# A change to a kernel

A Trainium2 kernel in raw Bass. Each change is traced through the code before it is run; then its result is given, and at the end why.

## The inputs

From the reference program:

~~~python
D_MODEL = 1024
BATCH = 1
SEQ = 256
DEPTH = 2
N_GMLP_GROUPS = 8
GMLP_GROUP_DIM = 64
GMLP_WIDTH = N_GMLP_GROUPS * GMLP_GROUP_DIM
CHUNK = 128
N_SB_HEADS = 8
SB_HEAD_DIM = 64
SB_WIDTH = N_SB_HEADS * SB_HEAD_DIM
SB_BLOCK = 128
EVEN_IN_WIDTH = 2 * GMLP_WIDTH + 3 * SB_WIDTH
EVEN_MIX_WIDTH = GMLP_WIDTH + SB_WIDTH
CONV_WIDTH = D_MODEL
CONV_K = 3
N_GROUPS = 4
EXPERTS_PER_GROUP = 8
N_EXPERTS = N_GROUPS * EXPERTS_PER_GROUP
EXPERT_TOP_K = 2
EXPERT_FF = 512
EPS = 1e-6
N_EVEN = (DEPTH + 1) // 2
N_ODD = DEPTH // 2
kernel_name = "hybrid_gmlp_stickbreak_shortconv_hmoe"
_drawn_inputs = setup_inputs
def setup_inputs(seed: int = 0) -> dict:
    key = jax.random.key(seed)
    ks = jax.random.split(key, 18)
    f32 = jnp.float32
    nrm = lambda k, shape, scale: jax.random.normal(k, shape, f32) * scale
    return {
        "x": jax.random.normal(ks[0], (BATCH, SEQ, D_MODEL), f32),
        "even_w_in": nrm(ks[1], (N_EVEN, D_MODEL, EVEN_IN_WIDTH), D_MODEL ** -0.5),
        "even_w_out": nrm(ks[2], (N_EVEN, EVEN_MIX_WIDTH, D_MODEL), EVEN_MIX_WIDTH ** -0.5),
        "gmlp_w_s": nrm(ks[3], (N_EVEN, N_GMLP_GROUPS, CHUNK, CHUNK), CHUNK ** -0.5),
        "gmlp_b_s": 1.0 + nrm(ks[4], (N_EVEN, N_GMLP_GROUPS, CHUNK), 0.1),
        "gmlp_v_gain": 1.0 + nrm(ks[5], (N_EVEN, N_GMLP_GROUPS, GMLP_GROUP_DIM), 0.05),
        "odd_w_in": nrm(ks[6], (N_ODD, D_MODEL, 3 * CONV_WIDTH), D_MODEL ** -0.5),
        "odd_conv_w": nrm(ks[7], (N_ODD, CONV_K, CONV_WIDTH), CONV_K ** -0.5),
        "odd_w_out": nrm(ks[8], (N_ODD, CONV_WIDTH, D_MODEL), CONV_WIDTH ** -0.5),
        "norm_mix": 1.0 + nrm(ks[9], (DEPTH, D_MODEL), 0.05),
        "norm_ffn": 1.0 + nrm(ks[10], (DEPTH, D_MODEL), 0.05),
        "router_group": nrm(ks[11], (DEPTH, D_MODEL, N_GROUPS), D_MODEL ** -0.5),
        "router_expert": nrm(ks[12], (DEPTH, N_GROUPS, D_MODEL, EXPERTS_PER_GROUP), D_MODEL ** -0.5),
        "w_gate": nrm(ks[13], (DEPTH, N_EXPERTS, D_MODEL, EXPERT_FF), D_MODEL ** -0.5),
        "w_up": nrm(ks[14], (DEPTH, N_EXPERTS, D_MODEL, EXPERT_FF), D_MODEL ** -0.5),
        "w_down": nrm(ks[15], (DEPTH, N_EXPERTS, EXPERT_FF, D_MODEL), EXPERT_FF ** -0.5),
        "norm_final": 1.0 + nrm(ks[16], (D_MODEL,), 0.05),
    }
def setup_inputs(seed=0):
    import zlib
    import numpy as np
    out = dict(_drawn_inputs(seed))
    spreads = {}
    factors = {}
    for name, (base, spread) in spreads.items():
        noise = np.random.default_rng([zlib.crc32(name.encode()), seed]).standard_normal(out[name].shape)
        drawn = base * np.exp(spread * noise) if base else spread * noise
        out[name] = __import__('jax').numpy.asarray(drawn.astype(out[name].dtype))
    for name, factor in factors.items():
        out[name] = (out[name] * factor).astype(out[name].dtype)
    return out
~~~

## The kernel

This version passes the check below. Parts that the changes do not touch are left out, as marked.

~~~python
# ... lines 1 to 4 stand in the diff
I32 = mybir.dt.int32
ALU = mybir.AluOpType
ACT = mybir.ActivationFunctionType
AX_X = mybir.AxisListType.X
P = 128
D = 1024
S = 256
TT = S // P
K = D // P
HD = 64
NH = 8
W1 = NH * HD
G = 4
# ... lines 18 to 25 stand in the diff
LINEAR = 40.0
RING = 9
SLOT = 4096
TRI = 3
# ... lines 30 to 38 stand in the diff
L_GAIN = L_MOE[1] + 3 * NE
def trunk(nc, x_in, even_w_in, even_w_out, gmlp_w_s, gmlp_b_s, gmlp_v_gain, odd_w_in, odd_conv_w,
          odd_w_out, norm_mix, norm_ffn, router_group, router_expert, w_gate, w_up, w_down,
          norm_final, out):
    with ExitStack() as ctx:
        def sb(name, cols, dt=F32, rows=P):
            return ctx.enter_context(nc.sbuf_tensor(name, [rows, cols], dt))
        def sem(name):
            return ctx.enter_context(nc.semaphore(name))
        ring = sb("ring", RING * SLOT)
        x = sb("x", TT * D)[:, :].rearrange("p (t d) -> p t d", t=TT)
        hn_flat = sb("hn", TT * D)
        hn = hn_flat[:, :].rearrange("p (t k q) -> p t k q", t=TT, k=K)
# ... lines 52 to 57 left out
        xb = scr[:, :]
# ... lines 59 to 64 left out
        ws = m[:, 2048:3072].rearrange("p (g s) -> p g s", g=NH)
        bs = m[:, 3072:3584].rearrange("p (j t) -> p j t", j=4)
        cbuf = m[:, 0:1024].rearrange("p (j t) -> p j t", j=4)
# ... lines 68 to 87 stand in the diff
        eq = temp(TT * NE).rearrange("p (t e) -> p t e", t=TT)
        oh1 = temp(TT * NE).rearrange("p (t e) -> p t e", t=TT)
        oh2 = temp(TT * NE).rearrange("p (t e) -> p t e", t=TT)
        chosen = temp(TT * NE).rearrange("p (t e) -> p t e", t=TT)
# ... lines 92 to 101 stand in the diff
        rows = sb("rows", P, rows=28)
        colsT = sb("colsT", 28)
        rgraw = sb("rgraw", 2 * K * G)[:, :].rearrange("p (l k g) -> p l k g", l=2, k=K)
        reraw = sb("reraw", 2 * K * NE)[:, :].rearrange("p (l g k e) -> p l g k e", l=2, g=G, k=K)
        rw = sb("rw", 2 * K * (G + NE))[:, :].rearrange("p (l k e) -> p l k e", l=2, k=K)
        ssq = sb("ssq", TT)
        rstd = sb("rstd", TT)
        ssv = sb("ssv", TT * NH)
# ... lines 110 to 118 stand in the diff
        x_loaded = [sem(f"x_loaded{t}") for t in range(TT)]
        smalls_loaded = [sem(f"smalls_loaded{i}") for i in range(7)]
# ... lines 121 to 126 stand in the diff
        std_ready, rstd_ready = sem("std_ready"), sem("rstd_ready")
        hn_dve, hn_act = sem("hn_dve"), sem("hn_act")
        turned, hT_dve, hT_act = sem("turned"), sem("hT_dve"), sem("hT_act")
        q_ready, q_taken = sem("q_ready"), sem("q_taken")
        k_ready, k_taken = sem("k_ready"), sem("k_taken")
        vv_ready, vv_taken = sem("vv_ready"), sem("vv_taken")
        v_ready, v_gelu = sem("v_ready"), sem("v_gelu")
        u_ready, u_gelu = sem("u_ready"), sem("u_gelu")
        ssv_ready, stdv_ready, vn_ready = sem("ssv_ready"), sem("stdv_ready"), sem("vn_ready")
        z_ready, clip_ready, ln_ready, sp_ready = sem("z_ready"), sem("clip_ready"), sem("ln_ready"), sem("sp_ready")
        s_ready, low_ready, a_ready = sem("s_ready"), sem("low_ready"), sem("a_ready")
        av_ready, av_taken = sem("av_ready"), sem("av_taken")
        ws_turned, ws_ready = sem("ws_turned"), sem("ws_ready")
        gate_ready, gate_taken = sem("gate_ready"), sem("gate_taken")
        o_ready = sem("o_ready")
        pc_ready, pc_taken = sem("pc_ready"), sem("pc_taken")
        ph_ready, y_made = sem("ph_ready"), sem("y_made")
        pb_ready, zc_ready = sem("pb_ready"), sem("zc_ready")
        logits_ready, exps_ready, exp2_ready, d_ready = sem("logits_ready"), sem("exps_ready"), sem("exp2_ready"), sem("d_ready")
        gsub_ready, chosen_ready, rank_ready, extra_ready = sem("gsub_ready"), sem("chosen_ready"), sem("rank_ready"), sem("extra_ready")
        sel_ready, gathered, xg_ready = sem("sel_ready"), sem("gathered"), sem("xg_ready")
        wsel_ready, cmb_turned, cmb_ready = sem("wsel_ready"), sem("cmb_turned"), sem("cmb_ready")
# ... lines 149 to 155 stand in the diff
            return ring[:, (n % RING) * SLOT:(n % RING + 1) * SLOT]
        def wide(n):
            return slot(n).rearrange("p (k f) -> p k f", k=K)
        def tall(n):
# ... lines 160 to 165 stand in the diff
            return e + ((NE + 1) * l + 2)
        def after_chunk(l, T, q):
            return T * CHUNKS + (CHUNKS * TRIS * l + q + 1)
        @block.sync
        def _(sp):
            def used_up(n):
                for l in range(2):
                    if L_MOE[l] <= n < L_MOE[l] + 3 * NE:
                        e, mat = divmod(n - L_MOE[l], 3)
                        return (gate_used, gu_ready, y_ready)[mat], after(l, e)
                if n < L_MOE[0]:
                    return ((q_ready, 2), (k_ready, 2), (vv_ready, 2), (v_ready, 2), (u_ready, 2),
                            (out_half, 1), (o_ready, TT))[n - L_EVEN]
                return ((pc_ready, 2), (ph_ready, 2), (pb_ready, 2), (pc_ready, 4), (ph_ready, 4), (pb_ready, 4),
                        (out_half, 2), (o_ready, 3 * TT))[n - L_ODD]
            def load(n, src, dst):
                sp.dma_start(dst, src).then_inc(landed[n % RING], 16)
            def fill(n, src, dst):
                if n >= RING:
                    sp.wait_ge(*used_up(n - RING))
                load(n, src, dst)
            def cols(w, c):
# ... lines 188 to 190 left out
            def expert(l, b, i):
                e = b * TRI + i
                for mat, (w, used) in enumerate(((w_gate, gate_used), (w_up, gu_ready), (w_down, y_ready))):
                    n = L_MOE[l] + 3 * i + mat
                    src = w[l, e].rearrange("(j p) d -> p j d", p=P) if mat == 2 else \
                        w[l, e].rearrange("(p k) f -> p k f", k=K)
                    dst = tall(n) if mat == 2 else wide(n)
                    if isinstance(b, int):
                        fill(n + b * RING, src, dst)
                    else:
                        sp.wait_ge(used, after(l, e - TRI))
                        load(n, src, dst)
            def experts(l):
                for i in range(TRI):
                    expert(l, 0, i)
                with sp.Fori(1, TURNS) as b:
                    for i in range(TRI):
                        expert(l, b, i)
                for i in range(REST):
# ... lines 210 to 231 stand in the diff
            for n, c in enumerate((2, 4, 0, 3, 5, 1)):
                fill(L_ODD + n, cols(odd_w_in[0], c), wide(L_ODD + n))
            for r in range(2):
                fill(L_ODD + 6 + r, outrows(odd_w_out[0], r), tall(L_ODD + 6 + r))
            experts(1)
            fill(L_GAIN, norm_final.partition_broadcast(P), slot(L_GAIN)[:, 0:D])
            for t in range(TT):
                sp.wait_ge(final_ready, t + 1)
                sp.dma_start(out[0, t * P:(t + 1) * P, :], fin[:, t, :]).then_inc(out_stored, 16)
            sp.wait_ge(out_stored, 16 * TT)
        @block.gpsimd
        def _(pool):
            steps = [0]
            def link(ins):
                steps[0] += 1
                ins.then_inc(pool_step, 1)
                pool.wait_ge(pool_step, steps[0])
# ... lines 249 to 258 left out
            pool.memset(diag[:, :], 0.0)
            link(pool.memset(cw[:, :], 0.0))
            ramp(ident, 0, -1, 1, ALU.not_equal, 1.0)
            ramp(below, 0, 1, -1, ALU.is_gt, 0.0)
# ... lines 263 to 280 stand in the diff
            def link(ins):
# ... lines 282 to 296 stand in the diff
                    if n == 0:
                        act.wait_ge(x_loaded[t], 16)
                    else:
                        act.wait_ge(x_ready, TT * (n - 1) + t + 1)
# ... lines 301 to 304 left out
                act.activation(ssq[:, :], ssq[:, :], ACT.Sqrt, bias=eps[:, 0:1], scale=1.0 / D).then_inc(std_ready, 1)
            def norm(n):
                squares(n)
                act.wait_ge(rstd_ready, n + 1)
                act.activation(hn[:, 1].rearrange("p k q -> p q k"), x[:, 1, :].rearrange("p (q k) -> p q k", k=K),
                               ACT.Copy, scale=rstd[:, 1:2]).then_inc(hn_act, 1)
                if n == 0:
                    act.wait_ge(smalls_loaded[0], 16)
                    act.wait_ge(smalls_loaded[1], 16)
                for j in (1, 3):
                    act.wait_ge(turned, 4 * n + j + 1)
# ... lines 316 to 320 left out
            def even():
# ... lines 322 to 334 left out
                def weights(h0):
                    for h in range(h0, h0 + 4):
# ... lines 337 to 339 left out
                        act.activation(att[h % 4][:, P:2 * P], bank[h % 4][:, P:2 * P], ACT.Exp).then_inc(a_ready, 1)
                logs(0)
                weights(0)
                for t in range(TT):
                    act.wait_ge(v_ready, t + 1)
                    act.activation(v[:, t, :], bank[6 + t][:, :], ACT.Gelu).then_inc(v_gelu, 1)
# ... lines 346 to 349 left out
                for a in range(2):
                    src = gmlp_b_s[0].rearrange("(j a) t -> a j t", a=2)[a]
                    act.dma_start(bs[64 * a:64 * a + 64], src.partition_broadcast(HD)).then_inc(bs_loaded, 16)
# ... lines 353 to 358 left out
            def odd():
                for s in range(2):
                    if s:
                        act.wait_ge(y_made, 2)
                    for j in range(2):
                        act.wait_ge(pc_ready, 2 * s + j + 1)
                        act.activation(cbuf[:, 2 * j:2 * j + 2, :], bank[j][:, :].rearrange("p (j t) -> p j t", j=2),
# ... lines 366 to 378 stand in the diff
                act.wait_ge(d_ready, l + 1)
                act.activation(e2, e2, ACT.Exp).then_inc(exp2_ready, 1)
                with act.Fori(0, TURNS) as b:
                    for i in range(TRI):
                        expert(l, b * TRI + i)
                for i in range(REST):
# ... lines 385 to 404 stand in the diff
            moe(0)
            norm(2)
            odd()
# ... lines 408 to 411 left out
        def _(dve):
            steps = [0]
            def link(ins):
                steps[0] += 1
                ins.then_inc(dve_step, 1)
                dve.wait_ge(dve_step, steps[0])
# ... lines 418 to 427 stand in the diff
                dve.wait_ge(rstd_ready, n + 1)
            def norm(n):
                if n:
                    update(n)
                inverse(n)
                dve.tensor_scalar(hn[:, 0].rearrange("p k q -> p q k"), x[:, 0, :].rearrange("p (q k) -> p q k", k=K),
                                  rstd[:, 0:1], None, ALU.mult).then_inc(hn_dve, 1)
                if n == 0:
                    dve.wait_ge(smalls_loaded[0], 16)
                    dve.wait_ge(smalls_loaded[1], 16)
                for j in (0, 2):
                    dve.wait_ge(turned, 4 * n + j + 1)
                    dve.tensor_tensor(hT[:, 2 * j:2 * j + 2, :], bank[4 + j][:, :].rearrange("p (k t) -> p k t", k=2),
                                      gains[:, n, 2 * j:2 * j + 2].unsqueeze(2).to_broadcast([P, 2, S]),
                                      ALU.mult).then_inc(hT_dve, 1)
            def even():
                dve.wait_ge(cols_turned, 1)
                dve.tensor_copy(colsT[:, :], bank[0][:, 0:28]).then_inc(cols_ready, 1)
                for j in range(2):
                    dve.wait_ge(k_ready, j + 1)
                    dve.tensor_copy(kT[:, 2 * j:2 * j + 2, :],
                                    bank[6 + j][:, :].rearrange("p (j t) -> p j t", j=2)).then_inc(k_taken, 1)
# ... lines 450 to 507 left out
            def odd():
                link(dve.memset(ybuf[:, :, 0:PAD], 0.0))
                for s in range(2):
# ... lines 511 to 516 left out
                    for tap in range(CONV):
                        for j in range(4):
                            w = colsT[:, tap * K + 4 * s + j:tap * K + 4 * s + j + 1]
                            src = ybuf[:, j, tap:tap + S]
# ... lines 521 to 531 left out
            def pick(dst, logits, top, scores, best, n):
                link(dve.tensor_reduce(top, logits, AX_X, ALU.max))
                link(dve.tensor_tensor(scores, logits, top.unsqueeze(2).to_broadcast([P, TT, n]), ALU.is_equal))
                ranks = rank32[:, 0:n].unsqueeze(1).to_broadcast([P, TT, n])
# ... lines 536 to 538 left out
            def route(l):
# ... lines 540 to 544 left out
                dve.sem_inc(gsub_ready, 1)
# ... lines 546 to 553 left out
                dve.tensor_tensor(e2, m2, m1, ALU.subtract).then_inc(d_ready, 1)
                dve.tensor_tensor(chosen, oh1, oh2, ALU.add).then_inc(chosen_ready, 1)
# ... lines 556 to 565 left out
                pos3 = pos[:, :].rearrange("p (t e) -> p t e", t=TT)[:, :, 0:NE]
                link(dve.tensor_tensor(cw3, oh1, oh2, ALU.add))
                dve.wait_ge(rank_ready, l + 1)
                link(dve.scalar_tensor_tensor(out=ml, in0=bank[5][:, 0:TT * NE].rearrange("p (t e) -> p t e", t=TT),
# ... lines 570 to 580 stand in the diff
            def select(l, T):
# ... lines 582 to 595 stand in the diff
                    dve.wait_ge(gathered, after_chunk(l, T, q))
                    b = (BA, BB)[q % 2]
                    dve.tensor_tensor(xg[:, KC * q:KC * (q + 1), :],
                                      b[:, 0:KC * TRI * CAP].rearrange("p (k c) -> p k c", k=KC),
                                      gains[:, 2 * l + 1, KC * q:KC * (q + 1)].unsqueeze(2).to_broadcast([P, KC, TRI * CAP]),
                                      ALU.mult).then_inc(xg_ready, 1)
            def expert(l, T, i, last_turn=False, last=False):
                e = T * TRI + i
                if i == 0 and not last_turn:
# ... lines 605 to 611 stand in the diff
                    dve.wait_ge(cmb_turned, after(l, e))
                    weigh(l, e + 1)
            def moe(l):
                dve.memset(cmb, 0.0).then_inc(cmb_ready, 1)
                dve.memset(yy, 0.0).then_inc(yy_ready, 1)
# ... lines 617 to 621 left out
                with dve.Fori(0, TURNS) as b:
                    for i in range(TRI):
                        expert(l, b, i)
# ... lines 625 to 656 stand in the diff
            norm(0)
            even()
            norm(1)
# ... lines 660 to 667 left out
            for t in range(TT):
                dve.scalar_tensor_tensor(out=fin[:, t, :], in0=x[:, t, :], scalar=rstd[:, t:t + 1],
                                         in1=slot(L_GAIN)[:, 0:D], op0=ALU.mult, op1=ALU.mult).then_inc(final_ready, 1)
        @block.tensor
        def _(pe):
            def norm(n):
                pe.wait_ge(hn_dve, n + 1)
                pe.wait_ge(hn_act, n + 1)
                for j in range(4):
# ... lines 677 to 680 left out
                    last.then_inc(turned, 1)
# ... lines 682 to 714 left out
            def even():
# ... lines 716 to 718 left out
                def scores(h):
# ... lines 720 to 722 left out
                    pe.matmul(b[:, S:S + P], kT[r, c, P:S], qT[r, c, P:S], start=False, stop=False,
                              skip_group_check=True).then_inc(z_ready, 1)
                def suffixes(h):
# ... lines 726 to 729 left out
                    pe.matmul(b[:, S:S + P], nlin[:, :], a[:, S:S + P], start=False, stop=True,
                              skip_group_check=True).then_inc(s_ready, 1)
                def values(h0, b):
                    for h in range(h0, h0 + 4):
# ... lines 734 to 738 left out
                        last = pe.matmul(o[:, P:S], vv[:, 1, w], a[:, S:S + P], start=False, stop=True,
                                         skip_group_check=True)
# ... lines 741 to 777 left out
            def odd():
# ... lines 779 to 786 left out
                    if s:
                        pe.wait_ge(zc_ready, 2)
                    channels(L + 3 * s + 2, (4, 5), pb_ready)
# ... lines 790 to 813 stand in the diff
            def turn_wsel():
                for t in range(TT):
# ... lines 816 to 824 stand in the diff
                    if q >= 2:
                        pe.wait_ge(xg_ready, after_chunk(l, T, q - 2))
                    b = (BA, BB)[q % 2]
# ... lines 828 to 831 left out
                    last.then_inc(gathered, 1)
            def expert(l, T, i):
                e = T * TRI + i
# ... lines 835 to 841 stand in the diff
                scatter()
                pe.wait_ge(wsel_ready, after(l, e))
                turn_wsel().then_inc(cmb_turned, 1)
# ... lines 845 to 859 stand in the diff
                                         rw[:, l, k, :], start=k == 0, stop=k == K - 1)
                last.then_inc(logits_ready, 1)
                pe.wait_ge(cmb_ready, after_z(l, -1))
                pe.wait_ge(yy_ready, after_z(l, -1))
# ... lines 864 to 873 left out
                pe.wait_ge(xg_ready, after_chunk(l, 0, CHUNKS - 1))
                with pe.Fori(0, TURNS) as T:
                    for i in range(TRI):
                        expert(l, T, i)
                for i in range(REST):
                    expert(l, TURNS, i)
                pe.wait_ge(yy_ready, after_z(l, NE - 1))
                pe.wait_ge(cmb_ready, after_z(l, NE - 1))
# ... lines 882 to 914 stand in the diff
            pe.transpose(bank[0][:, 0:28], rows[:, :], ident[0:28, 0:28]).then_inc(cols_turned, 1)
            norm(0)
# ... lines 917 to 940 left out
~~~

## The check

Each version is built for the chip and then run in the instruction-level simulator with its race detector on. The run must end, and the outputs must be finite and agree with the reference within bounds. A version can fail by a data race, a semaphore race, a deadlock, NaN or inf, wrong values, a read of memory that it has not written, or a refusal by the build. The simulator fills memory that was never written with NaN and refuses most reads of bytes that still belong to an earlier tile.

## Change 1, to the kernel above

~~~diff
--- before.py
+++ after.py
@@ -1,4 +1,4 @@
-from contextlib import ExitStack
+from contextlib import ExitStack, contextmanager
 import concourse.bass as bass
 from concourse import mybir
 F32 = mybir.dt.float32
@@ -18,8 +18,10 @@
 EG = 8
 NE = G * EG
 FF = 512
-FH = FF // 2
-CAP = 64
+CAP = 32
+NP = P // CAP
+FP = FF // NP
+DP = D // NP
 CONV = 3
 EPS = 1e-6
 BIG = 1e30
@@ -30,9 +32,10 @@
 TURNS = (NE - 1) // TRI
 REST = NE - TURNS * TRI
 TRIS = TURNS + 1
-CHUNKS = 4
+CHUNKS = 2
 KC = K // CHUNKS
-MAX_EXTRA = (S - 1) // CAP
+MAX_MORE = (S - 1) // CAP
+MAX_TOTAL = 2 * S // CAP
 L_EVEN = 0
 L_MOE = [7, 7 + 3 * NE + 8]
 L_ODD = 7 + 3 * NE
@@ -68,20 +71,20 @@
         PAD = CONV - 1
         ybuf = m[:, 1024:1024 + 4 * (S + PAD)].rearrange("p (j t) -> p j t", j=4)
         cv = m[:, 2080:3104].rearrange("p (j t) -> p j t", j=4)
-        xg = m[:, 0:1536].rearrange("p (k c) -> p k c", k=K)
-        sel = m[:, 1536:1920].rearrange("p (t c) -> p t c", t=TT)
-        wsel = m[:, 1920:2176].rearrange("p (t c) -> p t c", t=TT)
-        cmb = m[:, 2176:2432]
-        sg = m[:, 2432:2688]
-        hh = m[:, 2688:2944]
-        hhT = m[:, 2944:3200].rearrange("p (c s) -> p c s", c=2)
-        yy = m[:, 3200:3712]
-        tmp_at = [3712]
+        used_m = [0]
         def temp(cols):
-            at = tmp_at[0]
-            tmp_at[0] += cols
-            assert tmp_at[0] <= 5120
+            at = used_m[0]
+            used_m[0] += cols
+            assert used_m[0] <= 5120
             return m[:, at:at + cols]
+        xg = temp(K * TRI * CAP).rearrange("p (k c) -> p k c", k=K)
+        sel = temp(TT * TRI * CAP).rearrange("p (t c) -> p t c", t=TT)
+        wsel = temp(TT * P).rearrange("p (t c) -> p t c", t=TT)
+        cmb = temp(TT * P)
+        sg = temp(FP)
+        hh = temp(FP)
+        hhT = temp(P)
+        yy = temp(DP)
         lg = temp(TT * (G + NE)).rearrange("p (t e) -> p t e", t=TT)
         ml = temp(TT * NE).rearrange("p (t e) -> p t e", t=TT)
         ml2 = temp(TT * NE).rearrange("p (t e) -> p t e", t=TT)
@@ -92,10 +95,13 @@
         gs = temp(TT * G).rearrange("p (t g) -> p t g", t=TT)
         geq = temp(TT * G).rearrange("p (t g) -> p t g", t=TT)
         (gmax, gsum, gidx, m1, m2, i1, e2, den, wt1, wt2) = (temp(TT) for _ in range(10))
-        cnt = temp(NE)
-        over = temp(MAX_EXTRA + 2)
-        ident, below, upto, nlin, ones, nones, diag, slots = (sb(n, P) for n in (
-            "ident", "below", "upto", "nlin", "ones", "nones", "diag", "slots"))
+        over = temp(NE * MAX_MORE).rearrange("p (e r) -> p e r", e=NE)
+        more = temp(NE)
+        HALO = NE // 2
+        sums = [temp(HALO + NE) for _ in range(2)]
+        ident, below, upto, nlin, ones, nones, diag = (sb(n, P) for n in (
+            "ident", "below", "upto", "nlin", "ones", "nones", "diag"))
+        count = sb("count", S)
         rank32 = sb("rank32", NE)
         eps = sb("eps", 1)
         gains = sb("gains", 4 * K)[:, :].rearrange("p (n k) -> p n k", n=4)
@@ -110,9 +116,9 @@
         rsv = sb("rsv", TT * NH)
         pos = sb("pos", TT * (NE + 1))
         cw = sb("cw", TT * (NE + 1))
-        posx = sb("posx", TT * (NE + 1))
-        extra = sb("extra", 1, I32)
-        bank = [ctx.enter_context(nc.psum_tensor(f"bank{i}", [P, 512], F32)) for i in range(8)]
+        extra = sb("extra", 2 * NE + 1, I32)
+        psum = ctx.enter_context(nc.psum_tensor("psum", [P, 8, 512], F32))
+        bank = [psum[:, i, :] for i in range(8)]
         GU, YB, BA, BB = bank[4], bank[5], bank[6], bank[7]
         landed = [sem(f"landed{i}") for i in range(RING)]
         gate_used, out_half = sem("gate_used"), sem("out_half")
@@ -121,6 +127,7 @@
         final_ready = sem("final_ready")
         ws_loaded, bs_loaded, out_stored = sem("ws_loaded"), sem("bs_loaded"), sem("out_stored")
         pool_step, consts_ready = sem("pool_step"), sem("consts_ready")
+        router_ready = sem("router_ready")
         dve_step, act_step = sem("dve_step"), sem("act_step")
         cols_turned, cols_ready = sem("cols_turned"), sem("cols_ready")
         x_ready = sem("x_ready")
@@ -149,7 +156,7 @@
         gu_ready, silu_ready, h_ready = sem("gu_ready"), sem("silu_ready"), sem("h_ready")
         h_turned, hhT_ready, y_ready, yy_ready = sem("h_turned"), sem("hhT_ready"), sem("y_ready"), sem("yy_ready")
         xs = [{n: sem(f"x{n}{l}") for n in (
-            "landed", "gate", "pos", "sel", "gathered", "xg", "gu", "silu", "h", "turned", "evac", "y", "yy", "done")}
+            "landed", "gate", "sel", "gathered", "xg", "gu", "silu", "h", "turned", "evac", "y", "yy", "done")}
             for l in range(2)]
         block = ctx.enter_context(nc.Block())
         def slot(n):
@@ -160,6 +167,22 @@
             return slot(n).rearrange("p (j d) -> p j d", j=4)
         def wait_landed(eng, n, turns=0):
             eng.wait_ge(landed[n % RING], (turns + (n // RING + 1)) * 16)
+        @contextmanager
+        def further(eng):
+            total = eng.value_load(extra[0:1, 2 * NE:2 * NE + 1], min_val=0, max_val=MAX_TOTAL)
+            @contextmanager
+            def each():
+                with eng.Fori(0, NE) as e:
+                    blocks = eng.value_load(extra[0:1, bass.ds(e, 1)], min_val=0, max_val=MAX_MORE)
+                    before = eng.value_load(extra[0:1, bass.ds(e + NE, 1)], min_val=0, max_val=MAX_TOTAL)
+                    with eng.If(blocks > 0):
+                        with eng.Fori(0, blocks) as r:
+                            yield e, r, before + r + 1
+                    eng.nop()
+            each.total = total
+            with eng.If(total > 0):
+                yield each
+            eng.nop()
         def after(l, e):
             return e + (NE * l + 1)
         def after_z(l, e):
@@ -210,22 +233,31 @@
                     expert(l, TURNS, i)
                 X = xs[l]
                 sp.wait_ge(extra_ready, l + 1)
-                blocks = sp.value_load(extra[0:1, 0:1], min_val=0, max_val=MAX_EXTRA)
-                with sp.If(blocks > 0):
-                    with sp.Fori(0, blocks) as r:
-                        with sp.Fori(0, NE) as e:
-                            for mat, w in enumerate((w_gate, w_up, w_down)):
-                                sp.wait_ge(X[("done", "gate", "gu")[mat]], r * NE + e + 1)
-                                if mat < 2:
-                                    src = w[l, e].rearrange("(p k) f -> p k f", k=K)
-                                    dst = xb.rearrange("p (k f) -> p k f", k=K)
-                                else:
-                                    src = w[l, e].rearrange("(j p) d -> p j d", p=P)
-                                    dst = xb.rearrange("p (j d) -> p j d", j=4)
-                                sp.dma_start(dst, src).then_inc(X["landed"], 16)
-                sp.nop()
+                with further(sp) as each:
+                    with each() as (e, r, n):
+                        for mat, w in enumerate((w_gate, w_up, w_down)):
+                            sp.wait_ge(X[("done", "gate", "gu")[mat]], n)
+                            if mat < 2:
+                                src = w[l, e].rearrange("(p k) f -> p k f", k=K)
+                                dst = xb.rearrange("p (k f) -> p k f", k=K)
+                            else:
+                                src = w[l, e].rearrange("(j p) d -> p j d", p=P)
+                                dst = xb.rearrange("p (j d) -> p j d", j=4)
+                            sp.dma_start(dst, src).then_inc(X["landed"], 16)
+            def small_loads():
+                sp.dma_start(rows[0:24, :], odd_conv_w[0].rearrange("c (j p) -> (c j) p", p=P)).then_inc(smalls_loaded[2], 16)
+                sp.dma_start(rows[24:28, :], gmlp_v_gain[0].rearrange("(j a) d -> j (a d)", a=2)).then_inc(smalls_loaded[3], 16)
+                for l in range(2):
+                    sp.dma_start(rgraw[:, l], router_group[l].rearrange("(p k) g -> p k g", k=K)).then_inc(smalls_loaded[5], 16)
+                    sp.dma_start(reraw[:, l], router_expert[l].rearrange("g (p k) e -> p g k e", k=K)).then_inc(smalls_loaded[6], 16)
+            for t in range(TT):
+                sp.dma_start(x[:, t, :], x_in[0, t * P:(t + 1) * P, :]).then_inc(x_loaded[t], 16)
+            sp.dma_start(gains[:, 0:4:2, :], norm_mix.rearrange("n (p k) -> p n k", k=K)).then_inc(smalls_loaded[0], 16)
+            sp.dma_start(gains[:, 1:4:2, :], norm_ffn.rearrange("n (p k) -> p n k", k=K)).then_inc(smalls_loaded[1], 16)
             for n, c in enumerate((2, 3, 4, 1, 0)):
                 fill(L_EVEN + n, cols(even_w_in[0], c), wide(L_EVEN + n))
+                if n == 0:
+                    small_loads()
             for r in range(2):
                 fill(L_EVEN + 5 + r, outrows(even_w_out[0], r), tall(L_EVEN + 5 + r))
             experts(0)
@@ -263,18 +295,18 @@
             ramp(upto, 0, 1, -1, ALU.is_ge, 0.0)
             ramp(diag, 0, 1, -1, ALU.is_gt, -BIG)
             ramp(nlin, 0, -1, 1, ALU.is_ge, 0.0)
-            pool.iota(slots[:, :].rearrange("p (h c) -> p h c", h=2), [[0, 2], [1, CAP]], base=0,
-                      channel_multiplier=0, allow_small_or_imprecise_dtypes=True)
+            pool.iota(count[:, :], [[1, S]], base=0, channel_multiplier=0, allow_small_or_imprecise_dtypes=True)
+            pool.memset(pos[:, :], -1.0)
             link(pool.iota(rank32[:, :], [[-1, NE]], base=NE, channel_multiplier=0,
                            allow_small_or_imprecise_dtypes=True))
+            pool.sem_inc(consts_ready, 1)
             for i in (5, 6):
                 pool.wait_ge(smalls_loaded[i], 32)
             for l in range(2):
                 pool.tensor_copy(rw[:, l, :, 0:G], rgraw[:, l])
                 for g in range(G):
                     last = pool.tensor_copy(rw[:, l, :, G + EG * g:G + EG * (g + 1)], reraw[:, l, g])
-            link(last)
-            pool.memset(pos[:, :], -1.0).then_inc(consts_ready, 1)
+            last.then_inc(router_ready, 1)
         @block.scalar
         def _(act):
             steps = [0]
@@ -282,15 +314,6 @@
                 steps[0] += 1
                 ins.then_inc(act_step, 1)
                 act.wait_ge(act_step, steps[0])
-            for t in range(TT):
-                act.dma_start(x[:, t, :], x_in[0, t * P:(t + 1) * P, :]).then_inc(x_loaded[t], 16)
-            act.dma_start(gains[:, 0:4:2, :], norm_mix.rearrange("n (p k) -> p n k", k=K)).then_inc(smalls_loaded[0], 16)
-            act.dma_start(gains[:, 1:4:2, :], norm_ffn.rearrange("n (p k) -> p n k", k=K)).then_inc(smalls_loaded[1], 16)
-            act.dma_start(rows[0:24, :], odd_conv_w[0].rearrange("c (j p) -> (c j) p", p=P)).then_inc(smalls_loaded[2], 16)
-            act.dma_start(rows[24:28, :], gmlp_v_gain[0].rearrange("(j a) d -> j (a d)", a=2)).then_inc(smalls_loaded[3], 16)
-            for l in range(2):
-                act.dma_start(rgraw[:, l], router_group[l].rearrange("(p k) g -> p k g", k=K)).then_inc(smalls_loaded[5], 16)
-                act.dma_start(reraw[:, l], router_expert[l].rearrange("g (p k) e -> p g k e", k=K)).then_inc(smalls_loaded[6], 16)
             act.wait_ge(consts_ready, 1)
             def squares(n):
                 for t in range(TT):
@@ -366,13 +389,13 @@
                                        ACT.Copy).then_inc(pc_taken, 1)
             def expert(l, e):
                 act.wait_ge(gu_ready, after(l, e))
-                act.activation(sg, GU[:, 0:FH], ACT.Silu).then_inc(silu_ready, 1)
+                act.activation(sg, GU[:, 0:FP], ACT.Silu).then_inc(silu_ready, 1)
                 act.wait_ge(cmb_turned, after(l, e))
                 act.activation(cmb, BB[:, 0:S], ACT.Copy).then_inc(cmb_ready, 1)
                 act.wait_ge(h_turned, after(l, e))
-                act.activation(hhT, BA[:, 0:FH].rearrange("p (c s) -> p c s", c=2), ACT.Copy).then_inc(hhT_ready, 1)
+                act.activation(hhT, BA[:, 0:P], ACT.Copy).then_inc(hhT_ready, 1)
                 act.wait_ge(y_ready, after(l, e))
-                act.activation(yy, YB[:, :], ACT.Copy).then_inc(yy_ready, 1)
+                act.activation(yy, YB[:, 0:DP], ACT.Copy).then_inc(yy_ready, 1)
             def moe(l):
                 act.wait_ge(gsub_ready, l + 1)
                 act.activation(gs, gs, ACT.Exp).then_inc(exps_ready, 1)
@@ -385,20 +408,15 @@
                     expert(l, TURNS * TRI + i)
                 X = xs[l]
                 act.wait_ge(extra_ready, l + 1)
-                blocks = act.value_load(extra[0:1, 0:1], min_val=0, max_val=MAX_EXTRA)
-                with act.If(blocks > 0):
-                    with act.Fori(0, blocks) as r:
-                        with act.Fori(0, NE) as e:
-                            n = r * NE + e + 1
-                            act.wait_ge(X["gu"], n)
-                            act.activation(sg, GU[:, 0:FH], ACT.Silu).then_inc(X["silu"], 1)
-                            act.wait_ge(X["turned"], n)
-                            act.activation(cmb, BB[:, 0:S], ACT.Copy)
-                            act.activation(hhT, BA[:, 0:FH].rearrange("p (c s) -> p c s", c=2),
-                                           ACT.Copy).then_inc(X["evac"], 1)
-                            act.wait_ge(X["y"], n)
-                            act.activation(yy, YB[:, :], ACT.Copy).then_inc(X["yy"], 1)
-                act.nop()
+                with further(act) as each:
+                    with each() as (e, r, n):
+                        act.wait_ge(X["gu"], n)
+                        act.activation(sg, GU[:, 0:FP], ACT.Silu).then_inc(X["silu"], 1)
+                        act.wait_ge(X["turned"], n)
+                        act.activation(cmb, BB[:, 0:S], ACT.Copy)
+                        act.activation(hhT, BA[:, 0:P], ACT.Copy).then_inc(X["evac"], 1)
+                        act.wait_ge(X["y"], n)
+                        act.activation(yy, YB[:, 0:DP], ACT.Copy).then_inc(X["yy"], 1)
             norm(0)
             even()
             norm(1)
@@ -418,10 +436,9 @@
             def update(n):
                 for t in range(TT):
                     dve.wait_ge(o_ready, TT * (n - 1) + t + 1)
-                    for c in range(2):
-                        xc = x[:, t, 512 * c:512 * (c + 1)]
-                        last = dve.tensor_tensor(xc, bank[2 * t + c][:, :], xc, ALU.add)
-                    last.then_inc(x_ready, 1)
+                    src = psum[:, 2 * t:2 * t + 2, :] if n % 2 else psum[:, 0:NP, DP * t:DP * (t + 1)]
+                    xt = x[:, t, :].rearrange("p (c d) -> p c d", c=2 if n % 2 else NP)
+                    dve.tensor_tensor(xt, src, xt, ALU.add).then_inc(x_ready, 1)
             def inverse(n):
                 dve.wait_ge(std_ready, n + 1)
                 dve.reciprocal(rstd[:, :], ssq[:, :]).then_inc(rstd_ready, 1)
@@ -570,11 +587,23 @@
                                               scalar=1.0, in1=chosen, op0=ALU.add, op1=ALU.mult))
                 link(dve.tensor_scalar(pos3, ml, -1.0, None, ALU.add))
             def more_blocks(l):
-                link(dve.tensor_reduce(cnt[:, 0:1], bank[5][:, TT * NE:TT * NE + NE], AX_X, ALU.max))
-                for r in range(MAX_EXTRA):
-                    link(dve.tensor_scalar(over[:, r:r + 1], cnt[:, 0:1], float(CAP * (r + 1)), None, ALU.is_gt))
-                link(dve.tensor_reduce(over[:, MAX_EXTRA:MAX_EXTRA + 1], over[:, 0:MAX_EXTRA], AX_X, ALU.add))
-                link(dve.tensor_copy(extra[:, :], over[:, MAX_EXTRA:MAX_EXTRA + 1]))
+                limits = count[:, CAP:CAP * MAX_MORE + 1:CAP]
+                counts = bank[5][:, TT * NE:TT * NE + NE]
+                link(dve.tensor_tensor(over, counts.unsqueeze(2).to_broadcast([P, NE, MAX_MORE]),
+                                       limits.unsqueeze(1).to_broadcast([P, NE, MAX_MORE]), ALU.is_gt))
+                link(dve.tensor_reduce(more, over, AX_X, ALU.add))
+                for buf in sums:
+                    link(dve.memset(buf, 0.0))
+                link(dve.tensor_copy(sums[0][:, HALO:], more))
+                step, n = 1, 0
+                while step < NE:
+                    src, dst = sums[n % 2], sums[(n + 1) % 2]
+                    link(dve.tensor_tensor(dst[:, HALO:], src[:, HALO:], src[:, HALO - step:HALO - step + NE], ALU.add))
+                    step, n = 2 * step, n + 1
+                total = sums[n % 2]
+                link(dve.tensor_copy(extra[:, 0:NE], more))
+                link(dve.tensor_tensor(extra[:, NE:2 * NE], total[:, HALO:], more, ALU.subtract))
+                link(dve.tensor_copy(extra[:, 2 * NE:], total[:, HALO + NE - 1:]))
                 dve.sem_inc(extra_ready, 1)
             def at(e, t):
                 return (e + t * (NE + 1))
@@ -582,14 +611,15 @@
                 for i in range(TRI):
                     for t in range(TT):
                         c = at(T * TRI + i, t)
-                        last = dve.tensor_scalar(sel[:, t, CAP * i:CAP * (i + 1)], slots[:, 0:CAP],
+                        last = dve.tensor_scalar(sel[:, t, CAP * i:CAP * (i + 1)], count[:, 0:CAP],
                                                  pos[:, bass.ds(c, 1)], None, ALU.is_equal)
                 last.then_inc(sel_ready, 1)
             def weigh(l, e):
                 for t in range(TT):
                     c = at(e, t)
-                    last = dve.tensor_scalar(wsel[:, t, :], slots[:, :], pos[:, bass.ds(c, 1)], cw[:, bass.ds(c, 1)],
-                                             ALU.is_equal, ALU.mult)
+                    last = dve.tensor_scalar(wsel[:, t, :].rearrange("p (n c) -> p n c", n=NP),
+                                             count[:, 0:CAP].unsqueeze(1).to_broadcast([P, NP, CAP]),
+                                             pos[:, bass.ds(c, 1)], cw[:, bass.ds(c, 1)], ALU.is_equal, ALU.mult)
                 last.then_inc(wsel_ready, 1)
             def gather(l, T):
                 for q in range(CHUNKS):
@@ -605,7 +635,7 @@
                     select(l, T + 1)
                 dve.wait_ge(gu_ready, after(l, e))
                 dve.wait_ge(silu_ready, after(l, e))
-                dve.tensor_tensor(hh, GU[:, FH:2 * FH], sg, ALU.mult).then_inc(h_ready, 1)
+                dve.tensor_tensor(hh, GU[:, FP:2 * FP], sg, ALU.mult).then_inc(h_ready, 1)
                 if i == TRI - 1:
                     gather(l, T + 1)
                 if not last:
@@ -625,32 +655,26 @@
                 for i in range(REST):
                     expert(l, TURNS, i, last_turn=True, last=i == REST - 1)
                 X = xs[l]
-                link(dve.tensor_copy(posx[:, :], pos[:, :]))
-                blocks = dve.value_load(extra[0:1, 0:1], min_val=0, max_val=MAX_EXTRA)
-                with dve.If(blocks > 0):
-                    with dve.Fori(0, blocks) as r:
-                        dve.tensor_scalar(posx[:, :], posx[:, :], float(-CAP), None, ALU.add).then_inc(X["pos"], 1)
-                        with dve.Fori(0, NE) as e:
-                            n = r * NE + e + 1
-                            dve.wait_ge(X["pos"], r + 1)
-                            dve.wait_ge(X["done"], n)
-                            for t in range(TT):
-                                c = at(e, t)
-                                dve.tensor_scalar(sel[:, t, 0:CAP], slots[:, 0:CAP], posx[:, bass.ds(c, 1)], None,
-                                                  ALU.is_equal)
-                                last = dve.tensor_scalar(wsel[:, t, :], slots[:, :], posx[:, bass.ds(c, 1)],
-                                                         cw[:, bass.ds(c, 1)], ALU.is_equal, ALU.mult)
-                            last.then_inc(X["sel"], 1)
-                            dve.wait_ge(X["gathered"], n)
-                            dve.tensor_tensor(xg[:, :, 0:CAP], BA[:, :].rearrange("p (k c) -> p k c", k=K),
-                                              gains[:, 2 * l + 1, :].unsqueeze(2).to_broadcast([P, K, CAP]),
-                                              ALU.mult).then_inc(X["xg"], 1)
-                            dve.wait_ge(X["gu"], n)
-                            dve.wait_ge(X["silu"], n)
-                            dve.tensor_tensor(hh, GU[:, FH:2 * FH], sg, ALU.mult).then_inc(X["h"], 1)
-                    dve.wait_ge(X["done"], blocks * NE + 1)
-                    dve.tensor_copy(posx[:, :], pos[:, :])
-                dve.nop()
+                with further(dve) as each:
+                    with each() as (e, r, n):
+                        dve.wait_ge(X["done"], n)
+                        for t in range(TT):
+                            c = at(e, t)
+                            ranks = count[:, bass.ds((r + 1) * CAP, CAP)]
+                            dve.tensor_scalar(sel[:, t, 0:CAP], ranks, pos[:, bass.ds(c, 1)], None, ALU.is_equal)
+                            last = dve.tensor_scalar(wsel[:, t, :].rearrange("p (n c) -> p n c", n=NP),
+                                                     ranks.unsqueeze(1).to_broadcast([P, NP, CAP]),
+                                                     pos[:, bass.ds(c, 1)], cw[:, bass.ds(c, 1)], ALU.is_equal, ALU.mult)
+                        last.then_inc(X["sel"], 1)
+                        dve.wait_ge(X["gathered"], n)
+                        dve.tensor_tensor(xg[:, :, 0:CAP], BA[:, 0:K * CAP].rearrange("p (k c) -> p k c", k=K),
+                                          gains[:, 2 * l + 1, :].unsqueeze(2).to_broadcast([P, K, CAP]),
+                                          ALU.mult).then_inc(X["xg"], 1)
+                        dve.wait_ge(X["gu"], n)
+                        dve.wait_ge(X["silu"], n)
+                        dve.tensor_tensor(hh, GU[:, FP:2 * FP], sg, ALU.mult).then_inc(X["h"], 1)
+                    dve.wait_ge(X["done"], each.total + 1)
+                    dve.tensor_copy(more[:, 0:1], more[:, 0:1])
             dve.wait_ge(consts_ready, 1)
             for t in range(TT):
                 dve.wait_ge(x_loaded[t], 16)
@@ -790,24 +814,24 @@
                 pe.wait_ge(y_made, 4)
                 pe.wait_ge(zc_ready, 2)
                 project_out(L + 6, lambda: pe.wait_ge(zc_ready, 4))
-            def gate_up(rhs, half_of, b, lo):
+            def gate_up(w, block_of, lo):
                 for k in range(K):
-                    for half in range(2):
-                        last = pe.matmul(b[CAP * half:CAP * (half + 1), lo:lo + FH], half_of(k),
-                                         rhs[:, k, FH * half:FH * (half + 1)], start=k == 0, stop=k == K - 1)
+                    for part in range(NP):
+                        last = pe.matmul(GU[CAP * part:CAP * (part + 1), lo:lo + FP], block_of(k),
+                                         w[:, k, FP * part:FP * (part + 1)], start=k == 0, stop=k == K - 1)
                 return last
-            def down(rhs):
-                for f in range(4):
-                    for half in range(2):
-                        last = pe.matmul(YB[CAP * half:CAP * (half + 1), :], hhT[:, f % 2, CAP * (f // 2):CAP * (f // 2 + 1)],
-                                         rhs[:, f, 512 * half:512 * (half + 1)], start=f == 0, stop=f == 3)
+            def down(w):
+                for f in range(NP):
+                    for part in range(NP):
+                        last = pe.matmul(YB[CAP * part:CAP * (part + 1), 0:DP], hhT[:, CAP * f:CAP * (f + 1)],
+                                         w[:, f, DP * part:DP * (part + 1)], start=f == 0, stop=f == NP - 1)
                 return last
             def scatter(start=False, signal=None):
                 for t in range(TT):
-                    for half in range(2):
-                        r = slice(CAP * half, CAP * (half + 1))
-                        last = pe.matmul(bank[2 * t + half][:, :], cmb[r, P * t:P * (t + 1)], yy[r, :],
-                                         start=start, stop=False, skip_group_check=True)
+                    for part in range(NP):
+                        r = slice(CAP * part, CAP * (part + 1))
+                        last = pe.matmul(bank[part][:, DP * t:DP * (t + 1)], cmb[r, P * t:P * (t + 1)], yy[r, :],
+                                         start=start and t == 0, stop=False, skip_group_check=True)
                     if signal is not None:
                         last.then_inc(signal, 1)
                 return last
@@ -816,9 +840,7 @@
                     last = pe.transpose(BB[:, P * t:P * (t + 1)], wsel[:, t, :], ident[:, :])
                 return last
             def turn_h():
-                for c in range(2):
-                    last = pe.transpose(BA[:, P * c:P * (c + 1)], hh[:, P * c:P * (c + 1)], ident[:, :])
-                return last
+                return pe.transpose(BA[:, 0:P], hh, ident[:, :])
             def gather(l, T):
                 pe.wait_ge(sel_ready, T + (TRIS * l + 1))
                 for q in range(CHUNKS):
@@ -835,7 +857,7 @@
                 n = L_MOE[l] + 3 * i
                 for mat in range(2):
                     wait_landed(pe, n + mat, T)
-                    last = gate_up(wide(n + mat), lambda k: xg[:, k, CAP * i:CAP * (i + 1)], GU, FH * mat)
+                    last = gate_up(wide(n + mat), lambda k: xg[:, k, CAP * i:CAP * (i + 1)], FP * mat)
                     last.then_inc((gate_used, gu_ready)[mat], 1)
                 pe.wait_ge(yy_ready, after_z(l, e - 1))
                 pe.wait_ge(cmb_ready, after_z(l, e - 1))
@@ -845,15 +867,16 @@
                 if i == TRI - 1:
                     pe.wait_ge(cmb_ready, after_z(l, e))
                     gather(l, T + 1)
-                    pe.wait_ge(xg_ready, after_chunk(l, T + 1, 2))
+                    pe.wait_ge(xg_ready, after_chunk(l, T + 1, 0))
                 pe.wait_ge(h_ready, after(l, e))
                 turn_h().then_inc(h_turned, 1)
                 pe.wait_ge(hhT_ready, after(l, e))
                 wait_landed(pe, n + 2, T)
                 down(tall(n + 2)).then_inc(y_ready, 1)
                 if i == TRI - 1:
-                    pe.wait_ge(xg_ready, after_chunk(l, T + 1, 3))
+                    pe.wait_ge(xg_ready, after_chunk(l, T + 1, CHUNKS - 1))
             def moe(l):
+                pe.wait_ge(router_ready, 1)
                 for t in range(TT):
                     for k in range(K):
                         last = pe.matmul(bank[4][:, (G + NE) * t:(G + NE) * (t + 1)], hT[:, k, P * t:P * (t + 1)],
@@ -882,33 +905,28 @@
                 X = xs[l]
                 scatter(signal=o_ready)
                 pe.wait_ge(extra_ready, l + 1)
-                blocks = pe.value_load(extra[0:1, 0:1], min_val=0, max_val=MAX_EXTRA)
-                with pe.If(blocks > 0):
+                with further(pe) as each:
                     xw, xt = xb.rearrange("p (k f) -> p k f", k=K), xb.rearrange("p (j d) -> p j d", j=4)
                     pe.sem_inc(X["done"], 1)
-                    with pe.Fori(0, blocks) as r:
-                        with pe.Fori(0, NE) as e:
-                            n = r * NE + e + 1
-                            pe.wait_ge(X["sel"], n)
-                            for k in range(K):
-                                for t in range(TT):
-                                    last = pe.matmul(BA[:, CAP * k:CAP * (k + 1)], hn[:, t, k, :], sel[:, t, 0:CAP],
-                                                     start=t == 0, stop=t == TT - 1)
-                            last.then_inc(X["gathered"], 1)
-                            pe.wait_ge(X["xg"], n)
-                            for mat in range(2):
-                                pe.wait_ge(X["landed"], (r * NE + e) * 48 + 16 * (mat + 1))
-                                last = gate_up(xw, lambda k: xg[:, k, 0:CAP], GU, FH * mat)
-                                last.then_inc(X[("gate", "gu")[mat]], 1)
-                            turn_wsel()
-                            pe.wait_ge(X["h"], n)
-                            turn_h().then_inc(X["turned"], 1)
-                            pe.wait_ge(X["evac"], n)
-                            pe.wait_ge(X["landed"], n * 48)
-                            down(xt).then_inc(X["y"], 1)
-                            pe.wait_ge(X["yy"], n)
-                            scatter().then_inc(X["done"], 1)
-                pe.nop()
+                    with each() as (e, r, n):
+                        pe.wait_ge(X["sel"], n)
+                        for k in range(K):
+                            for t in range(TT):
+                                last = pe.matmul(BA[:, CAP * k:CAP * (k + 1)], hn[:, t, k, :], sel[:, t, 0:CAP],
+                                                 start=t == 0, stop=t == TT - 1)
+                        last.then_inc(X["gathered"], 1)
+                        pe.wait_ge(X["xg"], n)
+                        for mat in range(2):
+                            pe.wait_ge(X["landed"], n * 48 - 16 * (2 - mat))
+                            gate_up(xw, lambda k: xg[:, k, 0:CAP], FP * mat).then_inc(X[("gate", "gu")[mat]], 1)
+                        turn_wsel()
+                        pe.wait_ge(X["h"], n)
+                        turn_h().then_inc(X["turned"], 1)
+                        pe.wait_ge(X["evac"], n)
+                        pe.wait_ge(X["landed"], n * 48)
+                        down(xt).then_inc(X["y"], 1)
+                        pe.wait_ge(X["yy"], n)
+                        scatter().then_inc(X["done"], 1)
             pe.wait_ge(consts_ready, 1)
             pe.wait_ge(smalls_loaded[2], 16)
             pe.wait_ge(smalls_loaded[3], 16)
~~~

### Trace

1. Hunks in order.
- `CAP` 64→32, `NP`=4, `FP`=128, `DP`=256; `CHUNKS` 4→2, so `KC`=4; `MAX_MORE`=7, `MAX_TOTAL`=16.
- Region `m` is packed by `temp`; `over` grows, `more` and `sums` are added; `slots` becomes `count`, and `posx` goes.
- `extra` grows to 65 ints; one `psum` tensor is sliced into `bank`; `router_ready` is added.
- `further` loops expert, then block, on SP, ACT, DVE and PE.
- Small loads move from ACT to SP; Pool signals constants earlier.
- DVE: `update` reads several banks at once; `more_blocks`, `weigh` and the extra path change.
- PE: `gate_up`, `down`, `scatter`, `turn_h`, `gather` waits and the extra path change.

2. Space in `m`: `xg` 768, `sel` to 960, `wsel` to 1216, `cmb` to 1472, `sg` 1600, `hh` 1728, `hhT` 1856, `yy` 2112. The routing temporaries follow, with `over` at 224 columns and `sums` at 96. `assert used_m[0] <= 5120` guards the end. Routing temporaries now overlap `ws` (2048:3072) and `cv` (2080:3104). Are those still live? The old `cmb` at 2176 already lay over both, and the new writes come after `norm`, whose update waits for `o_ready` from the projection that consumes the mixing results. In reverse, the pad `memset` of `ybuf` hits 1024, 1282, 1540 and 1798 (`wsel`, `cmb`, `sg`, `hhT`). It follows `norm(2)`, which waits for the final scatter. Ordered.

3. Constants. `count` iota and the `pos` memset precede `link(pool.iota(rank32...))`, then `pool.sem_inc(consts_ready, 1)`. The link waits for the last of them. Does that cover the two before it? Every core takes instructions in queue order, and completion of the last needs all eight cores, so each has passed its share of the earlier ones. The weights copied into `rw` now have `router_ready`, and PE has `pe.wait_ge(router_ready, 1)` before the logits. `rgraw` and `reraw` come from two DMAs each, and Pool waits for 32, the full count.

4. Moved loads. SP issues x, the gains and ring load 0, then `small_loads`. None waits, since `fill` waits only from n=9. The PE waits on `smalls_loaded[2]` and `[3]` are still fed. No cycle.

5. `more_blocks`. `count[:, 32:225:32]` gives 32..224, seven limits. A count of 256 gives 7 blocks. Prefix sum: halo 16, zeros in both buffers, steps 1, 2, 4, 8, 16. After n=5 the result is in `sums[1]`, as `sums[n % 2]` says. The step 16 read starts at column 0. Exclusive sums go to 32:64, total to 64. Operands: one PSUM input, one SBUF input, legal for VectorE. Each write is linked before the next read.

6. `further`. For block n=1: SP waits `done`≥1, given by `pe.sem_inc(X["done"], 1)`. PE waits `landed`≥48-32=16, then 32, then 48. A middle block, n=3: 112, 128, 144. The last n equals total; DVE then waits `done`≥total+1, which is the initial 1 plus total scatters. `ranks` starts at (r+1)*32, at most 224, ending at 256=S. The zero-block expert skips on all four engines alike. All engines read the same `extra`, and DVE rewrites it only in layer 1, after SP's odd loads and the other engines' norm work. Closed.

7. Expert arithmetic. `gate_up` writes quadrants 0, 32, 64, 96 of `GU`, 128 columns for each matrix: legal column tiles. Each quadrant's `start` clears only its own bits, and the gate group is finished before the up group begins. `turn_h` gives `hhT[f, 32*part+slot]`; `down` uses `hhT[:, 32f:32f+32]` against `w[:, f, ...]`, the right FFN chunk. `yy` rows 32*part hold D columns 256*part. `wsel` repeats the slots four times, so transposed rows match.

8. `gather` chunk: 4*96=384 columns fit a bank. Chunk 0 uses `BA`, chunk 1 `BB`. PE waits `after_chunk(l, T + 1, 0)` before `turn_h` refills `BA`, and `CHUNKS - 1` before the next `turn_wsel` can refill `BB`. Before the gather, `cmb_ready` frees `BB`. The removed waits are replaced consistently. The matmul lines of the gather are left out.

9. `scatter`: row tile `part` writes `bank[part]`. Do two row tiles share a bank? No: part 0 to bank 0, part 3 to bank 3, for both t. `start=start and t == 0` clears the bank's bits once; t=1 then finds bits clear in columns 256:512 and overwrites. A start on t=1 would have been unneeded, so the values hold.

10. The layout moved, though. Previously t=0 used banks 0 and 1, t=1 banks 2 and 3. Now t=0 writes columns 0:256 of banks 0..3 and t=1 columns 256:512 of the same four banks. The final call is `scatter(signal=o_ready)`, with `last.then_inc(signal, 1)` inside the t loop. At n=2: mixing gave `o_ready` 2, the MoE's t=0 gives 3, t=1 gives 4. DVE runs `dve.wait_ge(o_ready, TT * (n - 1) + t + 1)`, which is ≥3 for t=0, then reads `psum[:, 0:NP, DP * t:DP * (t + 1)]`, columns 0:256 of banks 0..3.

11. Is anything else holding DVE until t=1's four matmuls finish? With total 0 the `further` body, including its `done` wait, is skipped; DVE has only a value load and branches after its last expert work, so it already stands at the `o_ready` wait. PE has no wait between t=0 and t=1. Bytes are disjoint, but the Trainium skill's PSUM page says a TensorE write and a VectorE read in one bank × quadrant collide whatever the columns, and must be guarded by bank. All four quadrants of all four banks are shared here.

12. With total above 0, DVE waits for `done` and misses this overlap. Counts average 512/32=16 an expert, so total 0 is likely in at least one layer, though routing cannot be totalled here. For odd n, `update` keeps the two-banks-per-t split, matching the unchanged projection.

13. Weighing: sums, slot counts, semaphore values and bounds close. The open place is `update` after a MoE, reading banks 0..3 while t=1's scatter writes them. It is reached on the ordinary path whenever no overflow blocks exist. The doubt is whether the detector compares banks or only bytes. The forecast is a PSUM bank conflict between PE's t=1 scatter and DVE's t=0 update.

Verdict before the run: it fails with a data race (chance of passing: 42 in 100).

### Result

The version failed with a data race.

~~~text
PsumBankConflict: PSUM bank conflict (core 0): DVE READ(psum) and the earlier PE WRITE(psum) both use PSUM bank 0, partitions 0-31, and nothing orders them: the earlier instruction is PE instruction #3395 and engine DVE is only synchronized with PE instructions through #3394.
Prior Instruction I-2714 :  PE Matmult out=[dt.float32@psum_set+256:[[4096, 128], [1, 256]]] in=[dt.float32@m_set+1856:[[5120, 32], [1, 256]], dt.float32@m_set+1344:[[5120, 32], [1, 128]]] start_tensor_calc=False stop_tensor_calc=False tile_size=(32, 128) tile_position=(0, 0) 
Current Instruction I-1354 : DVE TensorTensor wait:S[o_ready]>=3 out=[dt.float32@x_set:[[2048, 128], [1, 1024]]] in=[dt.float32@psum_set:[[4096, 128], [512, 4], [1, 256]], dt.float32@x_set:[[2048, 128], [1, 1024]]] op=AluOpType.add  update:S[x_ready]++1
~~~

## Trying a fix

Step 10 found it, and step 11 saw no other hold. DVE passes o_ready>=3, synchronized through PE #3394; #3395 is scatter's t=1, part 0 matmul, writing psum+256 in bank 0. After a MoE, update must await both increments; odd updates keep separate banks per t.

~~~diff
--- before.py
+++ after.py
@@ -436,5 +436,5 @@
             def update(n):
                 for t in range(TT):
-                    dve.wait_ge(o_ready, TT * (n - 1) + t + 1)
+                    dve.wait_ge(o_ready, TT * (n - 1) + (t + 1 if n % 2 else TT))
                     src = psum[:, 2 * t:2 * t + 2, :] if n % 2 else psum[:, 0:NP, DP * t:DP * (t + 1)]
                     xt = x[:, t, :].rearrange("p (c d) -> p c d", c=2 if n % 2 else NP)
~~~

For n=2 and n=4 both reads now wait for 4 and 8, the increments on the last t=1 matmuls, so no scatter of the ordinary path is open on banks 0 to 3. PE raises both increments without needing this update, so no cycle arises, and odd n keeps its counts. The remaining risk is a second fault in the odd layer, the overflow path or layer 1, which the early stop hid; the trace found those parts closed. Chance of passing: 88 in 100.

The patched version passed the check.

The run confirms the new wait: DVE's update after a MoE now follows both halves of the signalled scatter. The patched version was not run on a chip. This cures the fault, and the order added is needed, since both halves share banks 0 to 3. It gives up only the t=0 update running beside t=1's scatter. The increment inside `scatter`'s t loop could be mended instead, with `o_ready`'s other thresholds recounted.

## Why change 1 failed

The deciding rule is in the Trainium skill's PSUM page: two engines on one bank × quadrant must be ordered, whatever the columns. Before the change t=0's update read banks 0 and 1 while t=1's scatter wrote banks 2 and 3, so the early signal was safe. A chip would be harmed if the accesses overlap: the page gives `PSUM_COLLISION` and mostly wrong read data.

The trace in hindsight. Steps 9 to 11 decided it, and they hold.

Step 12's "total 0 is likely in at least one layer" was a guess. The message supports it for layer 0, since a nonzero total would make DVE wait on `done`, past #3394. Step 13's doubt is settled: the checker compares banks, as the columns are disjoint. Step 8 rested partly on left-out gather lines; the patched version keeps them and passed.

To carry over. When a relayout makes successive pieces of a PSUM result share banks, check that every TensorE write to a bank × quadrant that a reader touches is ordered before or after that read, not merely the writes to the reader's columns. A "piece ready" signal that comes before such a write is safe only if something else orders the write against the read.
